# A change to a kernel

A Trainium2 kernel in raw Bass. Each change is traced through the code before it is run; then its result is given, and at the end why.

## The inputs

From the reference program:

~~~python
D_MODEL = 1024
BATCH = 1
SEQ = 512
DEPTH = 1
GRID_W = 64
NA_HEADS = 8
NA_HEAD_DIM = 64
NA_WIDTH = NA_HEADS * NA_HEAD_DIM
NA_WIN_ROWS = 8
NA_WIN_COLS = 16
DIFF_HEADS = 4
DIFF_HEAD_DIM = 64
DIFF_V_DIM = 2 * DIFF_HEAD_DIM
DIFF_QK = DIFF_HEADS * 2 * DIFF_HEAD_DIM
DIFF_WIDTH = DIFF_HEADS * DIFF_V_DIM
MIX_WIDTH = NA_WIDTH + DIFF_WIDTH
IN_WIDTH = 3 * NA_WIDTH + 2 * DIFF_QK + DIFF_WIDTH
IN_SPLITS = (NA_WIDTH, 2 * NA_WIDTH, 3 * NA_WIDTH, 3 * NA_WIDTH + DIFF_QK, 3 * NA_WIDTH + 2 * DIFF_QK)
ATTN_BLOCK = 128
T5_BUCKETS = 32
T5_MAX_DIST = 128
PEER_HEADS = 8
PEER_NKEYS = 128
PEER_N = PEER_NKEYS * PEER_NKEYS
PEER_DKEY = 256
PEER_TOPK = 16
PEER_CHUNK = 128
LN_EPS = 1e-5
DN_ALPHA = (2.0 * DEPTH) ** 0.25
DN_BETA = (8.0 * DEPTH) ** -0.25
NEG_BIG = -1e30
kernel_name = "hybrid_natten_diffattn_peer_encoder"
_drawn_inputs = setup_inputs
def setup_inputs(seed: int = 0) -> dict:
    key = jax.random.key(seed)
    ks = jax.random.split(key, 24)
    nrm = jax.random.normal
    f32 = jnp.float32
    d = D_MODEL
    return {
        "x": nrm(ks[0], (BATCH, SEQ, d), f32),
        "c": nrm(ks[1], (BATCH, d), f32),
        "w_ada": nrm(ks[2], (DEPTH, d, 6 * d), f32) * (0.2 * d ** -0.5),
        "b_ada": nrm(ks[3], (DEPTH, 6 * d), f32) * 0.01,
        "w_in": nrm(ks[4], (DEPTH, d, IN_WIDTH), f32) * d ** -0.5,
        "w_out": nrm(ks[5], (DEPTH, MIX_WIDTH, d), f32) * (MIX_WIDTH ** -0.5 * DN_BETA),
        "na_rpb": nrm(ks[6], (DEPTH, NA_HEADS, 2 * NA_WIN_ROWS - 1, 2 * NA_WIN_COLS - 1), f32) * 0.1,
        "t5_bias": nrm(ks[7], (T5_BUCKETS, DIFF_HEADS), f32) * 0.1,
        "lambda_q1": nrm(ks[8], (DEPTH, DIFF_HEAD_DIM), f32) * 0.1,
        "lambda_k1": nrm(ks[9], (DEPTH, DIFF_HEAD_DIM), f32) * 0.1,
        "lambda_q2": nrm(ks[10], (DEPTH, DIFF_HEAD_DIM), f32) * 0.1,
        "lambda_k2": nrm(ks[11], (DEPTH, DIFF_HEAD_DIM), f32) * 0.1,
        "diff_subln": 1.0 + 0.02 * nrm(ks[12], (DEPTH, DIFF_V_DIM), f32),
        "ln1_g": 1.0 + 0.02 * nrm(ks[13], (DEPTH, d), f32),
        "ln1_b": 0.02 * nrm(ks[14], (DEPTH, d), f32),
        "w_query": nrm(ks[15], (DEPTH, d, PEER_HEADS * PEER_DKEY), f32) * d ** -0.5,
        "sub_keys": nrm(ks[16], (DEPTH, 2, PEER_NKEYS, PEER_DKEY // 2), f32) * (PEER_DKEY // 2) ** -0.5,
        "expert_down": nrm(ks[17], (DEPTH, PEER_N, d), f32) * d ** -0.5,
        "expert_up": nrm(ks[18], (DEPTH, PEER_N, d), f32) * DN_BETA,
        "ln2_g": 1.0 + 0.02 * nrm(ks[19], (DEPTH, d), f32),
        "ln2_b": 0.02 * nrm(ks[20], (DEPTH, d), f32),
    }
def setup_inputs(seed=0):
    import zlib
    import numpy as np
    out = dict(_drawn_inputs(seed))
    spreads = {}
    factors = {'na_rpb': 2.71,
     'lambda_k1': 4.971,
     'lambda_q2': 5.427,
     'diff_subln': 2.797,
     'ln2_g': 2.835,
     'ln2_b': 2.949}
    for name, (base, spread) in spreads.items():
        noise = np.random.default_rng([zlib.crc32(name.encode()), seed]).standard_normal(out[name].shape)
        drawn = base * np.exp(spread * noise) if base else spread * noise
        out[name] = __import__('jax').numpy.asarray(drawn.astype(out[name].dtype))
    for name, factor in factors.items():
        out[name] = (out[name] * factor).astype(out[name].dtype)
    return out
~~~

## The kernel

This version passes the check below. Parts that the changes do not touch are left out, as marked.

~~~python
import math
from contextlib import ExitStack
import numpy as np
import concourse.bass as bass
from concourse import mybir
F32 = mybir.dt.float32
U32 = mybir.dt.uint32
ALU = mybir.AluOpType
ACT = mybir.ActivationFunctionType
AX_X = mybir.AxisListType.X
P = 128
D = 1024
SEQ = 512
TILES = SEQ // P
KB = D // P
HALF = 512
GRID_W = 64
GRID_H = SEQ // GRID_W
NA_HEADS, DH = 8, 64
WIN_ROWS, WIN_COLS = 8, 16
RPB_R, RPB_C = 2 * WIN_ROWS - 1, 2 * WIN_COLS - 1
DIFF_HEADS = 4
T5_BUCKETS, T5_MAX_DIST = 32, 128
PEER_HEADS, NKEYS, TOPK = 8, 128, 16
LN_EPS = 1e-5
ALPHA = 2.0 ** 0.25
LAMBDA_INIT = 0.8 - 0.6 * math.exp(-0.0)
NEG_BIG = -1e30
REMOVED = -3.4e38
T5_SPAN = SEQ + 3 * P
BANKS = 8
WSLOTS = 5
ADA_CHUNKS, IN_CHUNKS = 12, 6
ADA_FIRST = 4
STREAM = [("ada", i) for i in range(ADA_FIRST)]
for _i in range(IN_CHUNKS):
    STREAM += [("proj", _i)] + [("ada", i) for i in range(ADA_FIRST + 2 * _i, min(ADA_FIRST + 2 * _i + 2, ADA_CHUNKS))]
CHUNKS = len(STREAM)
HEAD_ORDER = [0, 1, 8, 2, 3, 9, 4, 5, 10, 6, 7, 11]
ATT = [(t, h) for t in range(TILES) for h in HEAD_ORDER]
STREAM_LOADS = [len(range(i, CHUNKS, WSLOTS)) for i in range(WSLOTS)]
NA_BIAS_SLOT = [0, 1]
T5_SLOT = 3
OUT_SLOT = [2, 4]
QUERY_SLOT = [0, 1, 2, 3]
DOWN_SLOTS, UP_SLOTS = 8, 16
HEADS = TILES * PEER_HEADS
LAG = 4
def maps_of(a):
    return 1 if ATT[a][1] < NA_HEADS else 2
def phase_a_groups():
    g = [("na_table", (j,)) for j in range(8)]
    g += [("t5_line", (h, s)) for h in range(DIFF_HEADS) for s in range(2)]
    g += [("keys_t", ())]
    for n, (kind, i) in enumerate(STREAM):
        g += [(kind, (n, i, b)) for b in range(4 if kind == "proj" else 1)]
        if n == ADA_FIRST - 1:
            g += [("h_t", (t, s)) for t in range(TILES) for s in range(2)]
    for a in range(len(ATT) + 3):
        if a < len(ATT):
            g += [("scores", (a, m)) for m in range(maps_of(a))]
        if 2 <= a < len(ATT) + 2:
            g += [("probs_t", (a - 2,))]
        if a >= 3:
            g += [("values", (a - 3,))]
    for t in range(TILES):
        g += [("mix_t", (t, s)) for s in range(2)]
        g += [("out", (t, s)) for s in range(2)]
    for t in range(TILES):
        g += [("u_t", (t, s)) for s in range(2)]
        for b in range(5):
            g += [("query", (t, b))] if b < 4 else []
            g += [("key_scores", (t, b - 1))] if b > 0 else []
    return g
GROUPS = phase_a_groups()
INDEX = {g: i for i, g in enumerate(GROUPS)}
ON_DVE = ("ada", "scores", "values", "out")
def evacuated(g):
    on_dve = GROUPS[g][0] in ON_DVE
    return on_dve, sum((GROUPS[i][0] in ON_DVE) == on_dve for i in range(g + 1))
LAST_PROJ = INDEX[("proj", (STREAM.index(("proj", IN_CHUNKS - 1)), IN_CHUNKS - 1, 3))]
LAST_ADA = INDEX[("ada", (STREAM.index(("ada", ADA_CHUNKS - 1)), ADA_CHUNKS - 1, 0))]
EVAC = [evacuated(g) for g in range(len(GROUPS))]
MAPS_BEFORE = [sum(maps_of(b) for b in range(a)) for a in range(len(ATT) + 1)]
DIFFS_BEFORE = [sum(maps_of(b) == 2 for b in range(a)) for a in range(len(ATT) + 1)]
def build(nc, x, c, w_ada, b_ada, w_in, w_out, na_rpb, t5_bias, lambda_q1, lambda_k1, lambda_q2,
          lambda_k2, diff_subln, ln1_g, ln1_b, w_query, sub_keys, expert_down, expert_up,
          ln2_g, ln2_b, na_place, t5_place, out):
    ctx = ExitStack()
    with ctx:
        def sb(name, shape, dt=F32):
            return ctx.enter_context(nc.sbuf_tensor(name, shape, dt))
        def sem(name):
            return ctx.enter_context(nc.semaphore(name))
        x_sb = sb("x_sb", [P, TILES, D])
        region_q, region_w = 16 * HALF, WSLOTS * KB * HALF
        big = sb("big", [P, region_q + region_w + 2 * D + KB * SEQ + 4096])
        at = region_q + region_w
        key_scores = big[:, at:at + 8192].rearrange("p (h n) -> p h n", h=TILES * PEER_HEADS)
        ln_tmp = big[:, at:at + 2 * D].rearrange("p (a d) -> p a d", a=2)
        region_h = big[:, at + 2 * D:at + 2 * D + KB * SEQ]
        misc = big[:, at + 2 * D + KB * SEQ:at + 2 * D + KB * SEQ + 4096]
        region_qw = big[:, 0:region_q + region_w]
        region_v = sb("region_v", [P, TILES, D])
        mods = sb("mods", [P, 4, D])
        ident = sb("ident", [P, P])
        keys_t = sb("keys_t", [P, 2, NKEYS])
        subln = sb("subln", [P, P])
        expert_idx = sb("expert_idx", [P, TILES * PEER_HEADS * TOPK], U32)
        small = sb("small", [P, 64])
        stats = sb("stats", [P, 2, 6])
        h_t = region_h[:, :].rearrange("p (k s) -> p k s", k=KB)
        mixed = region_h[:, :].rearrange("p (t d) -> p t d", t=TILES)
        t5_stage = region_h[:, :].rearrange("p (h j) -> p h j", h=DIFF_HEADS)
        ln2_rows = mods[:, 1:3, :]
        u_cur = mods[:, 0, :]
        qk_t = region_qw[:, 0:16 * HALF].rearrange("p (b s) -> p b s", s=HALF)
        na_stage = region_qw[:, 0:4096]
        t5_place_sb = region_qw[0:T5_BUCKETS, 4096:4096 + D]
        rpb_t = region_qw[0:T5_BUCKETS, 5120:5120 + NA_HEADS * RPB_R]
        t5_lhs = region_qw[0:T5_BUCKETS, 5248:5248 + DIFF_HEADS]
        t5_rep = region_qw[0:T5_BUCKETS, 5376:5376 + DIFF_HEADS * P].rearrange("p (h m) -> p h m", m=P)
        keys_nat = region_qw[:, 6144:6144 + 2 * P].rearrange("p (a k) -> p a k", a=2)
        mix_t = region_qw[:, 0:2048].rearrange("p (r k s) -> p r k s", r=2, k=KB)
        u_t = region_qw[:, 4096:5120].rearrange("p (k s) -> p k s", k=KB)
        ln1_rows = region_qw[:, 2048:4096].rearrange("p (a d) -> p a d", a=2)
        query_t = region_qw[:, 5120:7168].rearrange("p (b s) -> p b s", b=16)
        w_flat = [big[:, region_q + i * KB * HALF:region_q + (i + 1) * KB * HALF] for i in range(WSLOTS)]
        w_slot = [w.rearrange("p (k n) -> p k n", k=KB) for w in w_flat]
        t5_bias_sb = w_flat[T5_SLOT][:, 0:DIFF_HEADS * T5_SPAN].rearrange("p (h j) -> p h j", h=DIFF_HEADS)
        downs = [region_qw[:, i * D:(i + 1) * D] for i in range(4)] + [w_flat[4][:, i * D:(i + 1) * D] for i in range(4)]
        ups = region_qw[:, region_q:region_q + UP_SLOTS * D].rearrange("p (r d) -> p r d", d=D)
        zeros = region_qw[:, 4096:4096 + HALF]
        diag = region_qw[:, 4608:5120].rearrange("p (r m) -> p r m", r=4)
        gate_arg = region_qw[:, 7168:7680]
        weights = dots_all = region_qw[:, 7680:8192]
        na_place_sb = mods[0:T5_BUCKETS, :, :].rearrange("p t d -> p (t d)")
        v_sb = region_v
        u_sb = region_v
        x_norm = region_v
        ada_sum = misc[:, 0:1024].rearrange("p (r n) -> p r n", r=2)
        ones = misc[:, 3072:3200]
        mods_a = misc[:, 1024:3072].rearrange("p (a d) -> p a d", a=2)
        probs = misc[:, 0:3072].rearrange("p (r m s) -> p r m s", r=3, m=2)
        probs_t = misc[:, 3072:4096].rearrange("p (r k s) -> p r k s", r=2, k=4)
        head_scores = misc[:, 2048:2304].rearrange("p (a n) -> p a n", a=2)
        top_v = misc[:, 2304:2336].rearrange("p (a k) -> p a k", a=2)
        top_i = misc[:, 2336:2368].bitcast(U32).rearrange("p (a k) -> p a k", a=2)
        best_v = misc[:, 2368:2384]
        top_if = misc[:, 2560:2592].rearrange("p (a k) -> p a k", a=2)
        best_jf = misc[:, 2592:2624].rearrange("p (a k) -> p a k", a=2)
        best_ju = misc[:, 2624:2656].bitcast(U32).rearrange("p (a k) -> p a k", a=2)
        found = misc[:, 2656:2688].rearrange("p (a k) -> p a k", a=2)
        best_j = misc[:, 2688:2704].bitcast(U32)
        gate_exps = misc[:, 2816:2848].rearrange("p (r k) -> p r k", r=2)
        cand = misc[:, 2944:3200]
        match = misc[:, 3200:3712].rearrange("p (a k e) -> p a k e", a=2, k=TOPK)
        iota16 = sb("iota16", [P, TOPK])
        dots = misc[:, 3712:3744].rearrange("p (r k) -> p r k", r=2)
        acts = misc[:, 3744:3776].rearrange("p (r k) -> p r k", r=2)
        slot_w = misc[:, 3776:3808].rearrange("p (r k) -> p r k", r=2)
        gate_sum = misc[:, 3808:3810]
        cur_idx = sb("cur_idx", [P, 4, TOPK], U32)
        c_col = small[:, 0:8]
        c_exp = small[:, 8:16]
        max_neg = small[:, 16:22]
        row_sum = small[:, 22:28]
        row_inv = small[:, 28:34]
        mean_var = small[:, 34:36]
        var4 = small[:, 36:40]
        rstd4 = small[:, 40:44]
        neg_half = small[:, 44:48]
        neg_lambda = small[:, 48:49]
        lam = small[:, 49:51]
        inv_o = small[:, 51:52]
        row_max = small[:, 52:58]
        sums = ln_tmp[:, 0, :]
        lam_in = ln_tmp[:, 0, 0:4 * DH].rearrange("p (a d) -> p a d", a=4)
        bank = [ctx.enter_context(nc.psum_tensor(f"bank{i}", [P, HALF], F32)) for i in range(BANKS)]
        na_scr = nc.dram_tensor("na_scr", [GRID_W * NA_HEADS * RPB_R * GRID_W], F32, kind="Internal")
        t5_scr = nc.dram_tensor("t5_scr", [DIFF_HEADS * P * (D + 1)], F32, kind="Internal")
        tables_in = sem("tables_in")
        rpb_in = sem("rpb_in")
        x_in = sem("x_in")
        rows_in = sem("rows_in")
        mods_in = [sem(f"mods_in{i}") for i in range(2)]
        w_in_slot = [sem(f"w_in_slot{i}") for i in range(WSLOTS)]
        pe_group = sem("pe_group")
        act_evac = sem("act_evac")
        dve_evac = sem("dve_evac")
        ones_set = sem("ones_set")
        consts = sem("consts")
        na_written = sem("na_written")
        t5_written = sem("t5_written")
        na_bias_in = [sem(f"na_bias_in{i}") for i in range(2)]
        t5_bias_in = sem("t5_bias_in")
        ln1_in = sem("ln1_in")
        ln2_in = sem("ln2_in")
        c_ready = sem("c_ready")
        c_exp_done = sem("c_exp_done")
        lam_sum = sem("lam_sum")
        lam_exp = sem("lam_exp")
        dve_step = sem("dve_step")
        pool_step = sem("pool_step")
        var_ready = sem("var_ready")
        rstd_ready = sem("rstd_ready")
        h_ready = sem("h_ready")
        exp_done = sem("exp_done")
        diff_done = sem("diff_done")
        mixed_ready = sem("mixed_ready")
        u_ready = sem("u_ready")
        max_ready = sem("max_ready")
        ada_summed = sem("ada_summed")
        idx_ready = sem("idx_ready")
        pool_paced = sem("pool_paced")
        dve_paced = sem("dve_paced")
        act_paced = sem("act_paced")
        down_idx_copied = sem("down_idx_copied")
        up_idx_copied = sem("up_idx_copied")
        down_in = [sem(f"down_in{i}") for i in range(DOWN_SLOTS)]
        up_in = [sem(f"up_in{i}") for i in range(UP_SLOTS)]
        down_free = sem("down_free")
        up_free = sem("up_free")
        dots_done = sem("dots_done")
        act_done = sem("act_done")
        weight_done = sem("weight_done")
        weight_copied = sem("weight_copied")
        diag_done = sem("diag_done")
        slot_summed = sem("slot_summed")
        zero_set = sem("zero_set")
        tile_summed = sem("tile_summed")
        sum_read = sem("sum_read")
        sums_free = sem("sums_free")
        var2_ready = sem("var2_ready")
        sqrt_done = sem("sqrt_done")
        y_ready = sem("y_ready")
        stored = sem("stored")
        y_free = sem("y_free")
        slots_total = TILES * PEER_HEADS * TOPK
        first_attention = INDEX[("scores", (0, 0))]
        block = ctx.enter_context(nc.Block())
        @block.sync
        def _(sp):
            sp.dma_start(x_sb[:, :, :], x[0].rearrange("(t p) d -> p t d", p=P)).then_inc(x_in, 16)
            sp.dma_start(c_col, c.rearrange("a (k p) -> p (a k)", p=P), allow_slow_non_contiguous=True).then_inc(tables_in, 16)
            sp.dma_start(na_place_sb, na_place).then_inc(tables_in, 16)
            sp.dma_start(t5_place_sb, t5_place).then_inc(tables_in, 16)
            sp.dma_start(t5_lhs, t5_bias).then_inc(tables_in, 16)
# ... lines 249 to 256 left out
            def chunk_used(n):
                kind, i = STREAM[n]
                if kind == "ada":
                    sp.wait_ge(ada_summed, i + 1)
                else:
                    sp.wait_ge(pe_group, INDEX[("proj", (n, i, 3))] + 1)
            def load_chunk(n):
                kind, i = STREAM[n]
                src = (w_ada if kind == "ada" else w_in)[0, :, i * HALF:(i + 1) * HALF]
                if n >= WSLOTS:
                    chunk_used(n - WSLOTS)
                sp.dma_start(w_slot[n % WSLOTS], src.rearrange("(k p) n -> p k n", p=P))\
                  .then_inc(w_in_slot[n % WSLOTS], 16)
# ... lines 270 to 284 left out
            def load_na_bias(t):
                for half in range(2):
                    r = 2 * t + half
                    sp.dma_start(w_flat[NA_BIAS_SLOT[t % 2]][64 * half:64 * half + 64, :].rearrange("p (h s) -> p h s", h=NA_HEADS),
                                 bass.AP(na_scr, (WIN_ROWS - 1 - r) * GRID_W,
                                         [[NA_HEADS * RPB_R * GRID_W, GRID_W], [RPB_R * GRID_W, NA_HEADS],
                                          [1, SEQ]])).then_inc(na_bias_in[t % 2], 16)
# ... lines 292 to 320 left out
            sp.sem_inc(y_free, 1)
            with sp.Fori(0, TILES) as t:
                sp.wait_ge(y_ready, t + 1)
                sp.dma_start(out[0, bass.ts(t, P), :], ln_tmp[:, 1, :]).then_inc(stored, 16)
# ... lines 325 to 328 left out
        def _(pool):
            steps = [0]
            def link(ins):
                steps[0] += 1
                ins.then_inc(pool_step, 1)
                pool.wait_ge(pool_step, steps[0])
# ... lines 335 to 348 left out
            def gather_downs(head, k):
                pool.wait_ge(idx_ready, head + 1)
                nc.gpsimd.tensor_copy(cur_idx[:, k, :], expert_idx[:, bass.ds(head * TOPK, TOPK)])\
                  .then_inc(down_idx_copied, 1)
                pool.wait_ge(down_idx_copied, head + 1)
                for j in range(TOPK):
                    if j % 4 == 0:
                        pool.wait_ge(down_free, head * TOPK + j + 4)
                        pool.sem_inc(pool_paced, 1)
                    nc.gpsimd.indirect_dma_start(
                        downs[j % DOWN_SLOTS], None, expert_down[0],
                        bass.IndirectOffsetOnAxis(cur_idx[:, k, j:j + 1], 0)).then_inc(down_in[j % DOWN_SLOTS], 16)
            def gather_ups(head, k):
                nc.gpsimd.tensor_copy(cur_idx[:, 2 + k, :], expert_idx[:, bass.ds(head * TOPK, TOPK)])\
                  .then_inc(up_idx_copied, 1)
                pool.wait_ge(up_idx_copied, head + 1)
                for j in range(TOPK):
                    if j % 4 == 0:
                        pool.wait_ge(up_free, head * TOPK + j + 4)
                        pool.sem_inc(pool_paced, 1)
                    nc.gpsimd.indirect_dma_start(
                        ups[:, j, :], None, expert_up[0],
                        bass.IndirectOffsetOnAxis(cur_idx[:, 2 + k, j:j + 1], 0)).then_inc(up_in[j], 16)
            with pool.Fori(0, LAG // 2) as pair:
                for k in range(2):
                    gather_downs(pair * 2 + k, k)
            with pool.Fori(0, (HEADS - LAG) // 2) as pair:
                for k in range(2):
                    gather_downs(pair * 2 + k + LAG, k)
                    gather_ups(pair * 2 + k, k)
            with pool.Fori((HEADS - LAG) // 2, HEADS // 2) as pair:
                for k in range(2):
                    gather_ups(pair * 2 + k, k)
        @block.tensor
        def _(pe):
            def product(ps, pairs):
                last = None
                for i, (a, b) in enumerate(pairs):
                    last = nc.tensor.matmul(ps, a, b, start=(i == 0), stop=(i == len(pairs) - 1))
                return last
            pe.wait_ge(consts, 2)
# ... lines 390 to 491 left out
            pe.wait_ge(zero_set, 1)
            with pe.Fori(0, TILES) as t:
                pe.wait_ge(sum_read, t * 2 + 2)
                for s in range(2):
                    nc.tensor.matmul(bank[s][:, :], zeros[:, 0:P], zeros, start=True, stop=False)
                with pe.Fori(0, PEER_HEADS // 2) as pair:
                    for k in range(2):
                        for j in range(TOPK):
                            at = (t * (PEER_HEADS // 2) + pair) * 2 * TOPK + k * TOPK + j
                            pe.wait_ge(diag_done, at + 1)
                            pe.wait_ge(up_in[j], ((t * (PEER_HEADS // 2) + pair) * 2 + k + 1) * 16)
                            for s in range(2):
                                last = nc.tensor.matmul(bank[s][:, :], diag[:, j % 4, :],
# ... lines 505 to 511 left out
        def _(act):
# ... lines 513 to 516 left out
            for g, (kind, args) in enumerate(GROUPS):
# ... lines 518 to 567 left out
                elif kind == "key_scores":
                    t, b = args
                    at = t * PEER_HEADS + 2 * b
                    if (t, b) == (0, 0):
                        act.wait_ge(u_ready, TILES)
                    dst = key_scores[:, at:at + 2, :].rearrange("p h n -> p (h n)")
                nc.scalar.activation(dst, ps if kind in ("keys_t", "na_table", "h_t") else ps[:, :], ACT.Copy, scale=scale).then_inc(act_evac, 1)
            def front(head, k):
                act.wait_ge(dots_done, head + 1)
                act.sem_inc(act_paced, 1)
                nc.scalar.activation(gate_exps[:, k, :], gate_arg[:, bass.ds(head * TOPK, TOPK)], ACT.Exp,
                                     accum_out=gate_sum[:, k:k + 1]).then_inc(act_done, 1)
                nc.scalar.activation(acts[:, k, :], dots_all[:, bass.ds(head * TOPK, TOPK)], ACT.Gelu)\
                  .then_inc(act_done, 1)
            def diagonals(head, k):
                act.wait_ge(weight_done, head + 1)
                act.sem_inc(act_paced, 1)
                nc.scalar.activation(slot_w[:, k, :], weights[:, bass.ds(head * TOPK, TOPK)], ACT.Copy)\
                  .then_inc(weight_copied, 1)
                act.wait_ge(weight_copied, head + 1)
                for j in range(TOPK):
                    act.wait_ge(up_free, head * TOPK + j + UP_SLOTS - 4 + 1)
                    nc.scalar.activation(diag[:, j % 4, :], ident[:, :], ACT.Copy,
                                         scale=slot_w[:, k, j:j + 1]).then_inc(diag_done, 1)
            def take_sums(t):
                act.wait_ge(sums_free, t + 1)
                act.wait_ge(tile_summed, t + 1)
                for s in range(2):
                    nc.scalar.activation(sums[:, s * HALF:(s + 1) * HALF], bank[s][:, :], ACT.Copy).then_inc(sum_read, 1)
            def deviation(t):
                act.wait_ge(var2_ready, t + 1)
                nc.scalar.activation(rstd4[:, 0:1], mean_var[:, 1:2], ACT.Sqrt, bias=var4[:, 0:1]).then_inc(sqrt_done, 1)
            def weigh(pair):
                for k in range(2):
                    front(pair * 2 + k, k)
                    diagonals(pair * 2 + k, k)
            nc.scalar.activation(zeros.rearrange("p (a m) -> p a m", a=4), ident[:, :].unsqueeze(1)
                                 .to_broadcast([P, 4, P]), ACT.Copy, scale=0.0).then_inc(zero_set, 1)
            act.sem_inc(sum_read, 2)
            pairs = PEER_HEADS // 2
            weigh(0)
            with act.Fori(0, TILES - 1) as t:
                with act.Fori(1, pairs) as pair:
                    weigh(t * pairs + pair)
                take_sums(t)
                weigh(t * pairs + pairs)
                deviation(t)
            with act.Fori((TILES - 1) * pairs + 1, TILES * pairs) as pair:
                weigh(pair)
            take_sums(TILES - 1)
            deviation(TILES - 1)
        @block.vector
        def _(dve):
# ... lines 621 to 623 left out
            def link(ins):
                steps[0] += 1
                ins.then_inc(dve_step, 1)
                dve.wait_ge(dve_step, steps[0])
            def statistics(src):
                for s in range(2):
                    last = v.bn_stats(stats[:, s, :], src[:, s * HALF:(s + 1) * HALF])
                link(last)
                link(v.bn_aggr(mean_var, stats[:, :, :]))
            def rsqrt_var(width):
                norms[0] += 1
                dve.wait_ge(rstd_ready, norms[0])
            def normalise(dst, src):
                statistics(src)
                v.tensor_copy(var4[:, 0:1], mean_var[:, 1:2]).then_inc(var_ready, 1)
                rsqrt_var(1)
                link(v.tensor_scalar(dst, src, mean_var[:, 0:1], rstd4[:, 0:1], ALU.subtract, ALU.mult))
            def scale_heads(t):
                rsqrt_var(DIFF_HEADS)
                o4 = mixed[:, t, HALF:D].rearrange("p (h e) -> p h e", h=DIFF_HEADS)
                for i in range(DIFF_HEADS):
                    last = v.tensor_scalar(o4[:, i, :], o4[:, i, :], rstd4[:, i:i + 1], 1.0 - LAMBDA_INIT,
                                           ALU.mult, ALU.mult)
                link(last)
                v.tensor_tensor(o4, o4, subln[:, :].unsqueeze(1).to_broadcast([P, DIFF_HEADS, P]),
                                ALU.mult).then_inc(mixed_ready, 1)
# ... lines 650 to 693 left out
                    dst = (mods_a[:, part, :] if part < 2 else mods[:, part - 2, :])[:, s * HALF:(s + 1) * HALF]
                    v.scalar_tensor_tensor(out=dst, in0=ps[:, :], scalar=0.0 if part in (0, 3) else 1.0, in1=dst,
                                           op0=ALU.add, op1=ALU.add).then_inc(dve_evac, 1)
                elif kind == "h_t" and args[1] == 0:
                    t = args[0]
                    if t == 0:
                        dve.wait_ge(dve_evac, ADA_FIRST)
                    if t >= 2:
                        dve.wait_ge(pe_group, INDEX[("h_t", (t - 2, 1))] + 1)
                    h = ln_tmp[:, t % 2, :]
                    link(v.tensor_tensor(h, x_norm[:, t, :], mods_a[:, 1, :], ALU.mult))
                    v.tensor_tensor(h, h, mods_a[:, 0, :], ALU.add).then_inc(h_ready, 1)
                    if t == TILES - 1:
                        sum_chunk(ADA_FIRST)
                elif kind == "scores":
                    a, m = args
                    t, h = ATT[a]
                    slot = (a % 3) * 2 + m
                    if h == 0:
                        dve.wait_ge(na_bias_in[t % 2], 32 * (t // 2 + 1))
                    if (t, h) == (0, NA_HEADS):
                        dve.wait_ge(t5_bias_in, 16)
                    if h < NA_HEADS:
                        bias = w_flat[NA_BIAS_SLOT[t % 2]][:, h * SEQ:(h + 1) * SEQ]
                    else:
                        lo = SEQ - P - t * P
                        bias = t5_bias_sb[:, h - NA_HEADS, lo:lo + SEQ]
                    dve.wait_ge(pe_group, g + 1)
                    v.tensor_tensor_reduce(out=probs[:, a % 3, m, :], in0=ps[:, :], in1=bias, scale=1.0,
                                           scalar=-3.0e38, op0=ALU.add, op1=ALU.max,
                                           accum_out=row_max[:, slot:slot + 1]).then_inc(dve_evac, 1)
                    dve.wait_ge(dve_evac, EVAC[g][1])
                    v.tensor_scalar_mul(max_neg[:, slot:slot + 1], row_max[:, slot:slot + 1], -1.0)\
                     .then_inc(max_ready, 1)
                elif kind == "values":
                    a, = args
                    t, h = ATT[a]
                    dve.wait_ge(pe_group, g + 1)
                    if h < NA_HEADS:
                        slot = (a % 3) * 2
                        v.tensor_scalar(mixed[:, t, h * DH:(h + 1) * DH], ps[:, 0:DH], row_inv[:, slot:slot + 1],
                                        None, ALU.mult).then_inc(dve_evac, 1)
                    else:
                        lo = HALF + (h - NA_HEADS) * P
                        v.tensor_copy(mixed[:, t, lo:lo + P], ps[:, 0:P]).then_inc(dve_evac, 1)
                    if h == NA_HEADS + DIFF_HEADS - 1:
                        dve.wait_ge(dve_evac, EVAC[g][1])
                        o = mixed[:, t, HALF:D]
                        sq = ln_tmp[:, 0, 0:HALF]
                        link(v.tensor_tensor(sq, o, o, ALU.mult))
                        link(v.tensor_reduce(var4, sq.rearrange("p (h e) -> p h e", h=DIFF_HEADS), AX_X, ALU.add))
                        v.tensor_scalar_mul(var4, var4, 1.0 / P).then_inc(var_ready, 1)
                    if a == len(ATT) - 1:
                        scale_heads(t)
                    elif h == HEAD_ORDER[0] and t > 0:
                        scale_heads(t - 1)
                elif kind == "out":
                    t, s = args
                    if (t, s) == (0, 0):
                        dve.wait_ge(dve_evac, EVAC[LAST_ADA][1])
                        dve.wait_ge(ln1_in, 32)
                    y = ln_tmp[:, 0, s * HALF:(s + 1) * HALF]
                    xs = x_sb[:, t, s * HALF:(s + 1) * HALF]
                    dve.wait_ge(pe_group, g + 1)
                    v.tensor_tensor(y, ps[:, :], mods[:, 0, s * HALF:(s + 1) * HALF], ALU.mult).then_inc(dve_evac, 1)
                    dve.wait_ge(dve_evac, EVAC[g][1])
                    link(v.scalar_tensor_tensor(out=y, in0=xs, scalar=ALPHA, in1=y, op0=ALU.mult, op1=ALU.add))
                    if s == 1:
                        x1, tmp = x_sb[:, t, :], ln_tmp[:, 0, :]
                        normalise(x1, tmp)
                        link(v.tensor_tensor(x1, x1, ln1_rows[:, 0, :], ALU.mult))
                        link(v.tensor_tensor(x1, x1, ln1_rows[:, 1, :], ALU.add))
                        normalise(tmp, x1)
                        link(v.tensor_tensor(tmp, tmp, mods[:, 2, :], ALU.mult))
                        v.tensor_tensor(u_sb[:, t, :], tmp, mods[:, 1, :], ALU.add).then_inc(u_ready, 1)
                        dve.wait_ge(u_ready, t + 1)
                if kind == "scores" and args[1] == maps_of(args[0]) - 1 and args[0] >= 1:
                    finish_maps(v, dve, link, args[0] - 1, row_inv, row_sum, exp_done, neg_lambda, probs, diff_done)
                if kind == "probs_t" and args[0] == len(ATT) - 2:
                    finish_maps(v, dve, link, len(ATT) - 1, row_inv, row_sum, exp_done, neg_lambda, probs, diff_done)
            local = [0]
            def step(base, ins):
                local[0] += 1
                ins.then_inc(dve_step, 1)
                dve.wait_ge(dve_step, base + local[0])
            def step_alone(base, ins):
                step(base, ins)
                dve.sem_inc(dve_paced, 1)
            def side_step(ins):
                local[0] += 1
                ins.then_inc(dve_step, 1)
            def choose_head(base, at):
                local[0] = 0
                step_alone(base, v.tensor_copy(head_scores, key_scores_of(at)))
                h0, h1 = head_scores[:, 0, :], head_scores[:, 1, :]
                for lo in (0, 8):
                    top = top_v[:, :, lo:lo + 8]
                    where = top_i[:, :, lo:lo + 8]
                    side_step(v.max(top[:, 0, :], h0))
                    step_alone(base, v.max(top[:, 1, :], h1))
                    side_step(v.max_index(where[:, 0, :], top[:, 0, :], h0))
                    step_alone(base, v.max_index(where[:, 1, :], top[:, 1, :], h1))
                    if lo == 0:
                        side_step(v.match_replace(h0, top[:, 0, :], h0, REMOVED))
                        step_alone(base, v.match_replace(h1, top[:, 1, :], h1, REMOVED))
                step_alone(base, v.tensor_tensor(cand.rearrange("p (i j) -> p i j", i=TOPK),
                                           top_v[:, 0, :].unsqueeze(2).to_broadcast([P, TOPK, TOPK]),
                                           top_v[:, 1, :].unsqueeze(1).to_broadcast([P, TOPK, TOPK]), ALU.add))
                step_alone(base, v.max(best_v[:, 0:8], cand))
                step_alone(base, v.max_index(best_j[:, 0:8], best_v[:, 0:8], cand))
                step_alone(base, v.match_replace(cand, best_v[:, 0:8], cand, REMOVED))
                step_alone(base, v.max(best_v[:, 8:16], cand))
                step_alone(base, v.max_index(best_j[:, 8:16], best_v[:, 8:16], cand))
                v.tensor_scalar(best_ju[:, 0, :], best_j, 4, None, ALU.logical_shift_right)
                v.tensor_scalar(best_ju[:, 1, :], best_j, 15, None, ALU.bitwise_and)
                step(base, v.tensor_copy(top_if, top_i))
                step(base, v.tensor_copy(best_jf, best_ju))
                step(base, v.tensor_tensor(match.rearrange("p a k e -> p (a k) e"),
                                           best_jf.rearrange("p a k -> p (a k)").unsqueeze(2)
                                           .to_broadcast([P, 2 * TOPK, TOPK]),
                                           iota16[:, :].unsqueeze(1).to_broadcast([P, 2 * TOPK, TOPK]), ALU.is_equal))
                step(base, v.tensor_tensor(match, match, top_if.unsqueeze(2).to_broadcast([P, 2, TOPK, TOPK]), ALU.mult))
                step(base, v.tensor_reduce(found, match, AX_X, ALU.add))
                v.scalar_tensor_tensor(out=expert_idx[:, at * TOPK:(at + 1) * TOPK] if isinstance(at, int)
                                       else expert_idx[:, bass.ds(at * TOPK, TOPK)],
                                       in0=found[:, 0, :], scalar=float(NKEYS), in1=found[:, 1, :],
                                       op0=ALU.mult, op1=ALU.add).then_inc(idx_ready, 1)
            def key_scores_of(at):
                return key_scores[:, bass.ds(at, 1), :].rearrange("p h (a n) -> p (h a) n", a=2)
            def choose(head, base):
                choose_head(base, head)
                step(base, v.tensor_tensor(at_head(gate_arg, head), best_v, best_v[:, 0:1].to_broadcast([P, TOPK]),
                                           ALU.subtract))
                assert local[0] == CHOOSE_STEPS
            def at_head(a, head):
                return a[:, head * TOPK:(head + 1) * TOPK] if isinstance(head, int) else a[:, bass.ds(head * TOPK, TOPK)]
            def weigh(head, k, base):
                dve.wait_ge(act_done, (head + 1) * 2)
                local[0] = 0
                step(base, v.reciprocal(gate_sum[:, k:k + 1], gate_sum[:, k:k + 1]))
                v.scalar_tensor_tensor(out=at_head(weights, head), in0=gate_exps[:, k, :],
                                       scalar=gate_sum[:, k:k + 1], in1=acts[:, k, :],
                                       op0=ALU.mult, op1=ALU.mult).then_inc(weight_done, 1)
            def heads(pair, tile, base, weighs=True, choose_more=True):
                u_row = u_sb[:, tile, :] if isinstance(tile, int) else \
                    u_sb[:, bass.ds(tile, 1), :].rearrange("p a d -> p (a d)")
                v.tensor_copy(u_cur, u_row).then_inc(dve_step, 1)
                dve.wait_ge(dve_step, base + 1)
                dve.sem_inc(dve_paced, 1)
                base = base + 1
                for k in range(2):
                    head = pair * 2 + k
                    for j in range(TOPK):
                        slot = j % DOWN_SLOTS
                        dve.wait_ge(down_in[slot], (head * 2 + j // DOWN_SLOTS + 1) * 16)
                        v.tensor_tensor_reduce(out=downs[slot], in0=downs[slot], in1=u_cur, scale=1.0,
                                               scalar=0.0, op0=ALU.mult, op1=ALU.add,
                                               accum_out=dots[:, k, j:j + 1]).then_inc(down_free, 1)
                    dve.wait_ge(down_free, (head + 1) * TOPK + DOWN_SLOTS)
                    v.tensor_copy(at_head(dots_all, head), dots[:, k, :]).then_inc(dots_done, 1)
                    if weighs:
                        weigh(head - LAG, k, base)
                        base = base + 1
                    if choose_more:
                        choose(head + 2, base)
                        base = base + CHOOSE_STEPS
            dve.wait_ge(consts, 2)
            dve.wait_ge(act_evac, EVAC[INDEX[("key_scores", (0, 0))]][1])
            v.memset(var4[:, 0:1], LN_EPS)
            dve.sem_inc(down_free, DOWN_SLOTS)
            first = steps[0]
            choose(0, first)
            choose(1, first + CHOOSE_STEPS)
            dve.wait_ge(act_evac, EVAC[INDEX[("key_scores", (0, 3))]][1])
            def residual(t, base):
                local[0] = 0
                dve.wait_ge(sum_read, t * 2 + 4)
                step(base, v.tensor_tensor(sums, sums, mods[:, 3, :], ALU.mult))
                step(base, v.scalar_tensor_tensor(out=sums, in0=x_sb[:, t, :] if isinstance(t, int) else
                                                  x_sb[:, bass.ds(t, 1), :].rearrange("p a d -> p (a d)"),
                                                  scalar=ALPHA, in1=sums, op0=ALU.mult, op1=ALU.add))
                for s in range(2):
                    last = v.bn_stats(stats[:, s, :], sums[:, s * HALF:(s + 1) * HALF])
                step(base, last)
                dve.sem_inc(dve_paced, 1)
                v.bn_aggr(mean_var, stats[:, :, :]).then_inc(var2_ready, 1)
                assert local[0] == RESIDUAL_STEPS
            def finish(t, base):
                local[0] = 0
                dve.wait_ge(sqrt_done, t + 1)
                step(base, v.reciprocal(rstd4[:, 1:2], rstd4[:, 0:1]))
                step(base, v.tensor_scalar(sums, sums, mean_var[:, 0:1], rstd4[:, 1:2], ALU.subtract, ALU.mult))
                step(base, v.tensor_tensor(sums, sums, ln2_rows[:, 0, :], ALU.mult))
                assert local[0] == NORM_STEPS
                dve.wait_ge(y_free, t + 1)
                v.tensor_tensor(ln_tmp[:, 1, :], sums, ln2_rows[:, 1, :], ALU.add).then_inc(y_ready, 1)
                dve.wait_ge(y_ready, t + 1)
                dve.sem_inc(sums_free, 1)
            def round_of(t, base, last):
                pairs = PEER_HEADS // 2
                with dve.Fori(0, pairs - 1) as pair:
                    heads((t + 1) * pairs + pair, t + 1, base + pair * PAIR_STEPS)
                base = base + (pairs - 1) * PAIR_STEPS
                residual(t, base)
                base = base + RESIDUAL_STEPS
                heads((t + 1) * pairs + pairs - 1, t + 1, base, choose_more=not last)
                finish(t, base + PAIR_STEPS - (2 * CHOOSE_STEPS if last else 0))
            first += 2 * CHOOSE_STEPS
            with dve.Fori(0, LAG // 2) as pair:
                heads(pair, 0, first + pair * (PAIR_STEPS - 2), weighs=False)
            first += LAG // 2 * (PAIR_STEPS - 2)
            dve.wait_ge(act_evac, EVAC[INDEX[("key_scores", (TILES - 1, 3))]][1])
            with dve.Fori(0, (PEER_HEADS - LAG) // 2) as pair:
                heads(pair + LAG // 2, 0, first + pair * PAIR_STEPS)
            first += (PEER_HEADS - LAG) // 2 * PAIR_STEPS
            dve.sem_inc(sums_free, 1)
            dve.wait_ge(ln2_in, 32)
            with dve.Fori(0, TILES - 2) as t:
                round_of(t, first + t * ROUND_STEPS, False)
            first += (TILES - 2) * ROUND_STEPS
            round_of(TILES - 2, first, True)
            first += ROUND_STEPS - 2 * CHOOSE_STEPS
            with dve.Fori(0, LAG // 2) as pair:
                for k in range(2):
                    weigh(pair * 2 + k + HEADS - LAG, k, first + pair * 2 + k)
            residual(TILES - 1, first + LAG)
            finish(TILES - 1, first + LAG + RESIDUAL_STEPS)
CHOOSE_STEPS, RESIDUAL_STEPS, NORM_STEPS = 23, 3, 3
PAIR_STEPS = 1 + 2 * (CHOOSE_STEPS + 1)
ROUND_STEPS = PEER_HEADS // 2 * PAIR_STEPS + RESIDUAL_STEPS + NORM_STEPS
def finish_maps(v, dve, link, a, row_inv, row_sum, exp_done, neg_lambda, probs, diff_done):
    lo = (a % 3) * 2
    n = maps_of(a)
    dve.wait_ge(exp_done, MAPS_BEFORE[a + 1])
    link(v.reciprocal(row_inv[:, lo:lo + n], row_sum[:, lo:lo + n]))
    if n == 2:
        link(v.tensor_tensor(row_inv[:, lo + 1:lo + 2], row_inv[:, lo + 1:lo + 2], neg_lambda, ALU.mult))
        link(v.tensor_scalar(probs[:, a % 3, 1, :], probs[:, a % 3, 1, :], row_inv[:, lo + 1:lo + 2], None, ALU.mult))
        v.scalar_tensor_tensor(out=probs[:, a % 3, 0, :], in0=probs[:, a % 3, 0, :], scalar=row_inv[:, lo:lo + 1],
                               in1=probs[:, a % 3, 1, :], op0=ALU.mult, op1=ALU.add).then_inc(diff_done, 1)
def na_placement():
    col = np.arange(GRID_W)
    start = np.clip(col - WIN_COLS // 2, 0, GRID_W - WIN_COLS)
    valid = (col[None] >= start[:, None]) & (col[None] < start[:, None] + WIN_COLS)
    off = np.clip(col[None] - col[:, None], -(WIN_COLS - 1), WIN_COLS - 1) + WIN_COLS - 1
    place = np.zeros((T5_BUCKETS, GRID_W, GRID_W), np.float32)
    for o in range(RPB_C):
        place[o] = (off == o) & valid
    place[RPB_C] = np.where(valid, 0.0, NEG_BIG)
    return place.reshape(T5_BUCKETS, GRID_W * GRID_W)
def t5_placement():
    rel = np.arange(D) - (SEQ - 1)
    half = T5_BUCKETS // 2
    exact = half // 2
    n = np.abs(rel)
    far = np.maximum(n, 1).astype(np.float32)
    large = exact + (np.log(far / np.float32(exact)) / np.float32(math.log(T5_MAX_DIST / exact))
                     * np.float32(half - exact)).astype(np.int32)
    bucket = np.where(rel > 0, half, 0) + np.where(n < exact, n, np.minimum(large, half - 1))
    return (bucket[None] == np.arange(T5_BUCKETS)[:, None]).astype(np.float32)
_INS = ["x", "c", "w_ada", "b_ada", "w_in", "w_out", "na_rpb", "t5_bias", "lambda_q1", "lambda_k1",
        "lambda_q2", "lambda_k2", "diff_subln", "ln1_g", "ln1_b", "w_query", "sub_keys", "expert_down",
        "expert_up", "ln2_g", "ln2_b"]
def kernel(**inputs):
    import concourse.bacc as bacc
    from concourse.bass_utils import run_bass_kernel_spmd
    nc = bacc.Bacc("TRN2", target_bir_lowering=False, num_devices=1)
    given = {name: np.ascontiguousarray(inputs[name]) for name in _INS}
    given["na_place"] = na_placement()
    given["t5_place"] = t5_placement()
    arrays, args = {}, []
    for name, a in given.items():
        arrays[f"in_{name}"] = a
        args.append(nc.dram_tensor(f"in_{name}", a.shape, mybir.dt.from_np(a.dtype), kind="ExternalInput").ap())
    args.append(nc.dram_tensor("out_x", (1, SEQ, D), F32, kind="ExternalOutput").ap())
    build(nc, *args)
    r = run_bass_kernel_spmd(nc, [arrays], core_ids=[0])
    return r.results[0]["out_x"]
~~~

## The check

Each version is built for the chip and then run in the instruction-level simulator with its race detector on. The run must end, and the outputs must be finite and agree with the reference within bounds. A version can fail by a data race, a semaphore race, a deadlock, NaN or inf, wrong values, a read of memory that it has not written, or a refusal by the build. The simulator fills memory that was never written with NaN and refuses most reads of bytes that still belong to an earlier tile.

## Change 1, to the kernel above

~~~diff
--- before.py
+++ after.py
@@ -45,7 +45,7 @@
 QUERY_SLOT = [0, 1, 2, 3]
 DOWN_SLOTS, UP_SLOTS = 8, 16
 HEADS = TILES * PEER_HEADS
-LAG = 4
+LAG = 2
 def maps_of(a):
     return 1 if ATT[a][1] < NA_HEADS else 2
 def phase_a_groups():
@@ -902,10 +902,12 @@
             with dve.Fori(0, LAG // 2) as pair:
                 heads(pair, 0, first + pair * (PAIR_STEPS - 2), weighs=False)
             first += LAG // 2 * (PAIR_STEPS - 2)
+            with dve.Fori(0, (PEER_HEADS - LAG) // 2 - 1) as pair:
+                heads(pair + LAG // 2, 0, first + pair * PAIR_STEPS)
+            first += ((PEER_HEADS - LAG) // 2 - 1) * PAIR_STEPS
             dve.wait_ge(act_evac, EVAC[INDEX[("key_scores", (TILES - 1, 3))]][1])
-            with dve.Fori(0, (PEER_HEADS - LAG) // 2) as pair:
-                heads(pair + LAG // 2, 0, first + pair * PAIR_STEPS)
-            first += (PEER_HEADS - LAG) // 2 * PAIR_STEPS
+            heads(PEER_HEADS // 2 - 1, 0, first)
+            first += PAIR_STEPS
             dve.sem_inc(sums_free, 1)
             dve.wait_ge(ln2_in, 32)
             with dve.Fori(0, TILES - 2) as t:
~~~

### Trace

1. Hunks, in order.
 - `LAG = 4` becomes `LAG = 2`. It sets Pool's three gather loops, DVE's `weigh(head - LAG, ...)`, and the trip counts and step bases before and after the rounds.
 - The DVE hunk places two pair trips before the wait on `act_evac` for `("key_scores", (TILES - 1, 3))`, then one `heads(PEER_HEADS // 2 - 1, 0, first)`. It touches `key_scores`, `dve_step` bases and everything that `heads` touches.

2. Head coverage on DVE. The first loop has 1 trip: heads 0, 1, choosing 2, 3. The next has `(8 - 2) // 2 - 1` = 2 trips: pairs 1 and 2, heads 2 to 5, weighing 0 to 3 and choosing 4 to 7. Then pair 3 runs: heads 6, 7, weighing 4, 5 and choosing 8, 9. The rounds weigh up to head 29. The tail has 1 trip: `weigh(pair * 2 + k + HEADS - LAG, ...)` gives 30 and 31. Every head is weighed once.

3. Step bases. The no-weigh pair is PAIR_STEPS - 2 = 47, two trips add 98, and the single pair adds 49. The tail uses `first + LAG`, with one reciprocal step for each of 2 heads. The counts agree.

4. Does a choose read `key_scores` before its evacuation? Heads 4 to 7 are tile 0, covered by the earlier wait on `("key_scores", (0, 3))`. Heads 8 and 9 are chosen after the moved wait, since ACT evacuates in program order. Closed.

5. Pool order. It issues downs 0, 1; then downs(h+2), ups(h) for 15 pairs; then ups 30, 31. `gather_downs(h)` at j = 12 needs `down_free` h*16 + 16. With the seed of 8, that is eight finished dots of head h, so ups(h-2) follow those dots. DVE has reached them before its `weigh(h-2)`. This link alone makes no cycle.

6. Can ups(0) now land in `w_flat[0..3]`, the `QUERY_SLOT` weights, too early? Under LAG 4 they followed dots of head 4, after the DVE wait. Now they follow dots of head 2, before the moved wait. `gather_ups` also waits `up_free >= 4` for head 0, and the seed of `up_free` is among omitted lines. A seed by PE after its queries would hold the gathers back; an earlier one would leave an overlap unordered. This stays undecided.

7. ACT's order around a tile change, t = 0:
 - The inner `act.Fori(1, pairs)` weighs pairs 1 to 3, after `weigh(0)`: heads 0 to 7.
 - `take_sums(t)`.
 - `weigh(t * pairs + pairs)`: pair 4, heads 8, 9.
 - `deviation(t)`, whose first line is `act.wait_ge(var2_ready, t + 1)`.
 - Only then the next trip, starting with `front(10, 0)`.

 Each `front` adds 2 to `act_done`. Heads 0 to 9 therefore give 20 when ACT stands at `deviation(0)`.

8. Does `take_sums(0)` itself block? `sums_free` is raised once before the rounds. Its other wait is `tile_summed`, whose matmuls need `diag` of heads 0 to 7. `weigh(7)` on DVE happens at head 9, the second head of round 0. No cycle shows here.

9. DVE's round 0. `with dve.Fori(0, pairs - 1) as pair` runs pairs 4, 5, 6, so heads 8 to 13, before `residual(t, base)`. `weigh(head - LAG, k, base)` runs with:
 - heads 8, 9: weighs 6, 7, waiting `act_done` 14 and 16;
 - heads 10, 11: weighs 8, 9, waiting 18 and 20;
 - head 12: weighs 10, waiting `act_done` 22.

10. Who supplies 21 and 22? Only `front(10, 0)`, which ACT reaches after `deviation(0)`. That waits for `var2_ready` 1. The sole increment is at the end of `residual(0)`: `v.bn_aggr(mean_var, stats[:, :, :]).then_inc(var2_ready, 1)`, later in DVE's program than head 12. DVE waits for ACT and ACT for DVE. The Trainium skill's PSUM page states that the ScalarE and VectorE queues are strict FIFO, so neither can step past its wait.

11. Cross-check at LAG 4. Heads 12 and 13 would weigh 8 and 9, needing `act_done` 18 and 20, all issued before `deviation(0)`. `residual(0)` then ran, and head 14's weigh(10) came after it. The old lag matched the one pair ACT weighs between `take_sums` and `deviation`; the new lag asks for a pair more.

12. Other reuse. `front(h+2)` overwrites `gate_exps[:, k, :]` only after `diagonals(h)` has waited for `weight_done`. `cur_idx[:, 2 + k, :]` is rewritten after ups(h-1), whose j = 12 wait requires all matmuls of h-2. Both are ordered.

13. Weighing. The cycle of step 10 holds on every schedule that reaches head 12. The weight-slot overlap of step 6 would be met earlier, but depends on an unseen seed. The forecast is a hang in round 0, with DVE stopped at `act_done` 22 and ACT at `var2_ready` 1.

Verdict before the run: it deadlocks (chance of passing: 2 in 100).

### Result

The version deadlocked.

~~~text
DeadlockException: Deadlock detected!
simulate(): machine quiescent with 7 timeline(s) still parked — deadlock:
  Core 0: DVE waits for ACT, ACT waits for DVE.
  The program has branches, so an instruction said to be still to come may never run.
  Core 0: DVE is stuck at I-6035 (Reciprocal, kernel.py:833): act_done (Sem171) is 20 and must be >= 22. ACT I-3415 (Activation, kernel.py:578) adds 1 on each pass of its loop, and ACT is stuck in that loop at I-3770; 11 more instructions would add to it.
  Core 0: ACT is stuck at I-3770 (Activation, kernel.py:599): var2_ready (Sem180) is 0 and must be >= 1. DVE I-6373 (BNStatsAggregate, kernel.py:879) would add 1, but comes 175 instructions after I-6035, where DVE is stuck; 2 more instructions would add to it.
  Core 0: PL is stuck at I-563 (EventSemaphore, just before kernel.py:358): down_free (Sem168) is 216 and must be >= 220. DVE I-7606 (ISA, kernel.py:849) adds 1 on each pass of its loop, and DVE is stuck in that loop at I-6035; 127 more instructions would add to it.
  Core 0: PE is stuck at I-7336 (FusedRegOps, just before kernel.py:504): diag_done (Sem174) is 160 and must be >= 161. ACT I-3430 (Activation, kernel.py:590) adds 1 on each pass of its loop, and ACT is stuck in that loop at I-3770; 95 more instructions would add to it.
  Core 0: SP is stuck at I-7327 (FusedRegOps, just before kernel.py:324): y_ready (Sem182) is 0 and must be >= 1. DVE I-6779 (TensorTensor, kernel.py:889) would add 1, but comes 389 instructions after I-6035, where DVE is stuck; 2 more instructions would add to it.
~~~

## Trying a fix

Step 10 found this cycle: DVE's I-6035 wants `act_done` 22 but has 20, while ACT's I-3770 wants `var2_ready` 1 but has 0. Following step 11, ACT must weigh one more pair, heads 10 and 11, before `deviation(0)`.

~~~diff
--- before.py
+++ after.py
@@ -607,11 +607,13 @@
             pairs = PEER_HEADS // 2
             weigh(0)
+            weigh(1)
             with act.Fori(0, TILES - 1) as t:
-                with act.Fori(1, pairs) as pair:
+                with act.Fori(2, pairs) as pair:
                     weigh(t * pairs + pair)
                 take_sums(t)
                 weigh(t * pairs + pairs)
+                weigh(t * pairs + pairs + 1)
                 deviation(t)
-            with act.Fori((TILES - 1) * pairs + 1, TILES * pairs) as pair:
+            with act.Fori((TILES - 1) * pairs + 2, TILES * pairs) as pair:
                 weigh(pair)
             take_sums(TILES - 1)
~~~

ACT now issues fronts 10 and 11 before `deviation(0)`. Its `diagonals(11)` needs `weight_done` 12, which DVE gives at head 13, before `residual(0)`. Each of the 16 pairs is still weighed once: 2 ahead, 4 in each of 3 trips, 2 in the tail. Later rounds repeat the pattern. The remaining risk is a hidden race, such as the weight-slot overlap of step 6, or an unseen count; the run having passed head 11 makes it small. Chance of passing: 88 in 100.

The patched version passed the check.

The run confirms that the cycle is gone and that the simulator met no fault behind it; the patched version was not run on a chip. The patch cures the fault and keeps both the lag of 2 and the moved wait. On ACT, `deviation(t)` now comes after the diagonals of two pairs past `take_sums(t)` instead of one. The changed lines of the patch were only tested together.

## Why change 1 failed

Each engine meets its waits in program order: what DVE asks of ACT before `residual(t, base)` must be issued before ACT's `deviation(t)`. The rule comes from the code, and the PSUM page agrees that the ScalarE and VectorE queues are strict FIFO, so a chip would hang too (not run). The lag of 4 protected these lines, because `head - LAG` stopped within the one pair that ACT weighs after `take_sums(t)`.

The trace in hindsight. The forecast was right: steps 9 and 10 decided it and hold, with step 7's count of what ACT had issued, and step 11 says correctly why the old lag escaped.

Step 6 left the overlap of ups(0) with the query weights open on the unseen seed of `up_free`. The patched version keeps the moved wait and passed with the race detector on, so the simulator met no such race; this settles nothing about a chip.

Step 12's "requires all matmuls of h-2" also needs that seed, though it does not say so. A seed of 16, likely from `UP_SLOTS - 4 + 1` in `diagonals`, makes it hold.

To carry over. When a change shortens a software-pipeline lag between two engines, list both engines' program order around each tile boundary. Check that the consumer's last wait before its fixed tile-end work asks for no more than the producer issues before waiting for that work.
